# A change to a kernel

A Trainium2 kernel in raw Bass. Each change is traced through the code before it is run; then its result is given, and at the end why.

## The inputs

From the reference program:

~~~python
D_MODEL = 2048
BATCH = 1
SEQ = 256
DEPTH = 1
HEAD_DIM = 128
MOBA_HEADS = 8
MOBA_BLOCK = 256
MOBA_TOPK = 3
DSA_HEADS = 8
IDX_HEADS = 16
IDX_DIM = 64
DSA_TOPK_MAX = 256
D_FF = 4 * D_MODEL
ROPE_THETA = 10000.0
Q_CHUNK = 32
RMS_EPS = 1e-6
MOBA_W = MOBA_HEADS * HEAD_DIM
DSA_W = DSA_HEADS * HEAD_DIM
IN_SIZES = (3 * MOBA_W, 3 * DSA_W, IDX_HEADS * IDX_DIM, IDX_DIM, IDX_HEADS, D_MODEL, D_MODEL)
D_IN = 3 * MOBA_W + 3 * DSA_W + IDX_HEADS * IDX_DIM + IDX_DIM + IDX_HEADS + 2 * D_MODEL
MIX_WIDTH = D_MODEL
DSWA_HEADS = (MIX_WIDTH // 2) // HEAD_DIM
DSWA_CONFIGS = ((128, 1), (512, 4), (2048, 16))
ROT_DIM = HEAD_DIM // 4
ROPE_THETA_2 = 500000.0
MLA_HEADS = (MIX_WIDTH // 2) // HEAD_DIM
Q_LORA_RANK = 512
KV_LORA_RANK = 512
QK_NOPE_DIM = 128
QK_ROPE_DIM = 64
V_HEAD_DIM = 128
D_FF_2 = 4 * D_MODEL
Q_BLOCK = 128
NORM_EPS = 1e-6
NEG_INF = -1e30
A_WIDTH = DSWA_HEADS * HEAD_DIM
IN_COLS = 3 * A_WIDTH + Q_LORA_RANK + KV_LORA_RANK + QK_ROPE_DIM
def setup_inputs(seed=0):
    out = dict(first_inputs(seed))
    for name, value in second_inputs(seed + 1).items():
        if name != "x":
            out[name + "_2"] = value
    return out
def setup_inputs(seed=0):
    import zlib
    import numpy as np
    out = dict(_drawn_inputs(seed))
    spreads = {}
    factors = {'g_pre_mix': 2.67,
     'g_post_mix': 4.01,
     'g_pre_ffn': 6.216,
     'g_post_ffn': 5.18,
     'q_latent_norm_2': 8.0,
     'kv_latent_norm_2': 2.726,
     'norm_attn_post_2': 4.732,
     'norm_mlp_pre_2': 4.114,
     'norm_mlp_post_2': 4.998}
    for name, (base, spread) in spreads.items():
        noise = np.random.default_rng([zlib.crc32(name.encode()), seed]).standard_normal(out[name].shape)
        drawn = base * np.exp(spread * noise) if base else spread * noise
        out[name] = __import__('jax').numpy.asarray(drawn.astype(out[name].dtype))
    for name, factor in factors.items():
        out[name] = (out[name] * factor).astype(out[name].dtype)
    return out
~~~

## The kernel

This version passes the check below. Parts that the changes do not touch are left out, as marked.

~~~python
from collections import deque
from contextlib import ExitStack
import numpy as np
import concourse.bass as bass
from concourse import mybir
ALU = mybir.AluOpType
ACT = mybir.ActivationFunctionType
F32 = mybir.dt.float32
F32R = mybir.dt.float32r
I32 = mybir.dt.int32
AX_X = mybir.AxisListType.X
D = 2048
# ... lines 13 to 29 left out
SLABS = {
# ... lines 31 to 68 left out
def plan():
# ... lines 70 to 95 left out
    ada = [("a", c, j) for c in (3 * D, 3 * D + 1024, 2 * D, 2 * D + 1024, 4 * D, 4 * D + 1024) for j in range(8)]
# ... lines 97 to 104 left out
    kind, name, i = event
# ... lines 106 to 116 left out
def raw_slots(events):
    until = {5: events.index(("g", "kA@2", 0)), 3: events.index(("g", "qA", 0))}
    last, uses, out = {i: -1 for i in range(RAW + RAW_EARLY)}, [0] * (RAW + RAW_EARLY), []
    for n in range(len(events)):
# ... lines 121 to 123 left out
        out.append((i, uses[i], last[i]))
        last[i] = n
    return out
class Signal:
    counting = True
    def __init__(self, sem):
        self.sem, self.n, self.at = sem, 0, {}
    def tick(self, *keys):
        self.n += 1
        for k in keys:
            assert self.at.get(k, self.n) == self.n, k
            self.at[k] = self.n
        return self.sem, 1
    def __call__(self, key):
        return self.sem, 1 if Signal.counting else self.at[key]
# ... lines 139 to 144 left out
    def wait_ge(self, sem, value):
        return None
def work_of(items, engine):
    for item in items:
        if item[0] not in ("PE", "ACT", "DVE"):
# ... lines 150 to 152 left out
class Unmet:
    def __init__(self, eng):
        self.eng, self.seen = eng, {}
    def wait_ge(self, sem, value):
        if self.seen.get(sem, 0) < value:
            self.seen[sem] = value
            self.eng.wait_ge(sem, value)
# ... lines 160 to 180 left out
        super().__init__(eng)
        self.dma_start, self.memset = eng.dma_start, eng.memset
def segments(task):
    kind = task[0]
    if kind == "rope":
# ... lines 186 to 192 stand in the diff
    events = plan()
    items, pieces, parts = [], [], {}
    side, held, pending, tiles = deque(), deque(), [], deque()
    at = {"pos": 0, "ring": 0, "done": None}
    slots = [None] * RING
    def add(*item):
        items.append(item)
    def later(*task):
        side.append([task, 0])
    def steps(k=1):
        while k > 0 and side:
            task, i = side[0]
            if i == segments(task):
                side.popleft()
                continue
            side[0][1] += 1
            add("seg", task, i)
            k -= 1
    def finish(*task):
        while any(t == task for t, _ in side):
            steps(1)
    def drain():
        while side:
            steps(1)
    def split_piece(n, j, room=None, only=()):
        _, name, i = events[n]
        width = 128 if tall(name) else SLABS[name][2]
        chunk = slab_chunks(name)[i]
        if room is None:
            slot, before = at["ring"] % RING, slots[at["ring"] % RING]
            slots[slot] = len(pieces)
            at["ring"] += 1
        else:
            slot, before = room, at["done"]
        parts.setdefault(n, []).append(len(pieces))
        add(*only, "split", len(pieces))
        pieces.append({"n": n, "ks": chunk[j], "width": width, "w": width * len(chunk[j]),
                       "c": sum(width * len(q) for q in chunk[:j]), "slot": slot, "before": before,
                       "last": j == len(chunk) - 1})
    def split(n, room=None):
        if n < len(events) and events[n][0] == "g" and n not in parts:
            for j in range(len(slab_chunks(events[n][1])[events[n][2]])):
                split_piece(n, j, room and room[j])
    def ada(n):
        add("ada", n)
        return [n] if events[n][2] == {"s": 15, "p": 3, "a": 7}[events[n][0]] else []
    def colsum(n):
        add("colsum", n)
        if events[n][0] == "s":
# ... lines 242 to 244 left out
            for p in pairs:
                later("turnx", p)
    def flush():
        for n in pending:
            colsum(n)
        pending.clear()
    def products():
        while held:
            add("product", held.popleft())
    def evac(name, t, b):
        if (t, b) == (0, 0) and name in FIRST_EVAC:
            finish(*FIRST_EVAC[name])
        add("evac", name, t, b)
        if name in PRODUCTS:
            held.append((name, t, b))
            if len(held) > 1 and (t, b) != (1, 1):
                add("product", held.popleft())
    def run(name, rate=1, head=None, tail=None, room=None, begin=0, end=None, within=None):
        i, total = begin, len(slab_chunks(name))
        width = SLABS[name][2]
        while i < (end or total):
            n = at["pos"]
            assert events[n] == ("g", name, i), (events[n], name, i)
            nb = max(1, width // 512)
            pace = rate[i] if isinstance(rate, tuple) else rate
            hooks = {(0, nb - 1): lambda: steps((pace + 1) // 2)}
            if within:
                hooks[1, 0] = within
            many = 1
            if head is not None and i == 0:
                many, hooks = 3, head
            if tail is not None and i == total - 3:
                many, hooks = 3, tail
            for j in range(many):
                split(n + j)
            nx, sums = n + many, []
            while nx < len(events) and events[nx][0] != "g":
                if events[nx][2] == 0:
                    flush()
                    for m in sums:
                        colsum(m)
                    sums = []
                sums += ada(nx)
                nx += 1
            if hooks is not tail and hooks is not head:
                split(nx)
                if tail is not None and i == total - 4:
                    split(nx + 1, room)
            at["pos"] = nx
            if "begin" in hooks:
                hooks["begin"]()
# ... lines 296 to 298 left out
            ps = [p for m in range(n, n + many) for p in parts[m]]
            while tiles:
                add("tilelow", *tiles.popleft())
            if width < 128:
                add("thin", name, ps)
                at["done"] = ps[-1]
            elif tall(name):
                add("tile", name, ps, i)
                at["done"] = ps[-1]
                add("tileout", name, i)
# ... lines 309 to 319 stand in the diff
                            at["done"] = ps[-1]
                        if (t, b, "out") in hooks:
                            hooks[t, b, "out"]()
                        elif i + many == total:
                            evac(name, t, b)
                        if (t, b) in hooks:
                            hooks[t, b]()
                        if (t, b) == (0, nb - 1):
                            for m in due:
                                colsum(m)
                            due.clear()
            for m in due + late:
                colsum(m)
            pending.extend(sums)
            if hooks is head:
                split(nx)
            if hooks is not tail:
                steps(pace // 2)
            i += many
    def turn(c, t, k0):
        add("turn", c, t, k0)
        add("high", c, t, k0)
        add("low", c, t, k0)
    def tail_hooks(c, name):
        def early():
            products()
            split(at["pos"], [("HT", 1, 0), ("HT", 1, 1)])
        def second_early():
            split(at["pos"] + 1, EARLY_ROOM[c])
        def last_first():
            add("total", c, 0)
            products()
            add("total2", c, 0)
            update(c, 0, 0, 4)
        def first():
            add("total", c, 0)
            add("total2", c, 0)
            update(c, 0, 0, 4 if c == 0 else 2)
        def norm():
            add("ACT", "evac", name, 1, 0)
            add("norm", c, 0)
            add("DVE", "evac", name, 1, 0)
        def within():
            if c == 0:
                split_piece(at["pos"] + 2, 0, only=("ACT",))
# ... lines 365 to 382 stand in the diff
            add("update", c, t, i)
    def after(c, name):
        n = at["pos"]
        def second():
            for k0 in (0, 2, 4):
                turn(c, 1, k0)
        def normed_second():
            add("norm", c, 1)
        def products_in():
            products()
            update(c, 1, 2, 4)
            split(n + 3)
# ... lines 395 to 400 stand in the diff
            add("PE", "turn", c, 0, 4)
            add("ACT", "turn", c, 0, 4)
            add("ACT", "high", c, 0, 4)
            add("total", c, 1)
            add("DVE", "low", c, 0, 4)
# ... lines 406 to 412 stand in the diff
            add("ACT", "high", c, 0, 4)
            add("ACT", "total", c, 1)
            add("DVE", "split", parts[n + 2][0])
            add("DVE", "low", c, 0, 4)
            add("total2", c, 1)
# ... lines 418 to 434 stand in the diff
                if not tall(f"{f}u{g}{s}"):
                    later("gm", f, g, s)
            for s in range(2):
                hooks = None
                if (g, s) == (3, 1):
                    drain()
                    hooks = tail_hooks(1 if f == "f" else 3, f"{f}d31")
                run(f"{f}d{g}{s}", tail=hooks, room=[("M", 0) if f == "f" else ("HT", 0, 0), ("HT", 0, 1)])
            if g == 1 and f == "f":
                add("row", f, 1)
                later("srow", f)
                later("rot")
    def sums(n, dve=True):
        if dve:
            add("ada", n)
        add("rowvec", n)
    add("xsquare", 0)
    add("xnorm", 0)
# ... lines 453 to 460 left out
    add("xnorm", 1)
    add("xq", 0, 1)
    colsum(3)
    add("xturn", 0)
    split_piece(4, 0, only=("ACT",))
    add("xhalves", 0)
    add("DVE", "split", parts[4][0])
    split_piece(4, 1)
    add("xq", 1, 1)
    add("bank", "qi@0", parts[4], 0, 0, True, True)
    evac("qi@0", 0, 0)
# ... lines 472 to 474 left out
    evac("qi@0", 0, 1)
    sums(6)
    split(7)
    for b in range(2):
        add("bank", "qi@0", parts[4], 1, b, True, True)
        evac("qi@0", 1, b)
    at["done"] = parts[4][-1]
# ... lines 482 to 486 left out
    split_piece(10, 0)
    colsum(9)
    add("xhalves", 1)
    split_piece(10, 1)
    for b in range(2):
        add("bank", "qB@0", parts[7], 1, b, True, False)
    at["done"] = parts[7][-1]
    at["pos"] = 10
    for q in range(2):
# ... lines 496 to 498 left out
        if q == 0:
            run("qi@1", end=1, within=lambda: finish("turnx", X_TILES.index((PHASES[1], 2))))
        flush()
        finish("turnx", X_TILES.index((PHASES[q + 1], 2)))
# ... lines 503 to 505 left out
    later("ki")
    later("index")
# ... lines 508 to 513 left out
    later("attention", "B")
# ... lines 515 to 517 left out
    later("attention", "A")
# ... lines 519 to 521 left out
    finish("attention", "A")
    add("row", "mix", 0)
    run("ga0")
    run("ya0")
    later("mix", 0)
    run("ga1")
    finish("mix", 0)
    run("ya1")
    add("row", "mix", 1)
    later("mix", 1)
    later("srow", "mix")
# ... lines 533 to 537 left out
    later("latents")
    run("kr2")
    run("q2")
    finish("latents")
# ... lines 542 to 544 left out
    later("kr")
    later("attention", "M")
# ... lines 547 to 550 left out
    later("attention", "D")
    add("row", "att", 0)
    for s in range(2):
        run(f"ob{s}", 2)
    finish("attention", "D")
# ... lines 556 to 563 stand in the diff
    return events, items, pieces
LATE = (1, 2)
EARLY_ROOM = ([("M", 3), ("M", 5)], [("M", 1), ("M", 3)], [("M", 1), ("U", 1, 0)])
PRODUCTS = {"fd30": (1, 0), "fd31": (1, 1), "oa0": (2, 0), "oa1": (2, 1), "gd30": (3, 0), "gd31": (3, 1)}
def build(nc, stream, vecs, rows, consts, masks, x_in, pos_in, out):
# ... lines 569 to 573 left out
    def signal(name):
        made.append(Signal(sem(name)))
# ... lines 576 to 608 left out
    RN = sb("RN", [128, 2])
    bank = [ctx.enter_context(nc.psum_tensor(f"ps{i}", [128, 512], F32)) for i in range(8)]
# ... lines 611 to 613 left out
    pos_landed, ln_in, stored, ones_set = sem("pos_in"), sem("ln_in"), sem("stored"), sem("ones_set")
    row_in = [sem(f"row{i}_in") for i in range(6)]
    gemm, turned, score, value = signal("gemm"), signal("turned"), signal("score"), signal("value")
    colsum, rowvec = signal("colsum"), signal("rowvec")
    hi, evac_a, high, scaled = signal("hi"), signal("evac_a"), signal("high"), signal("scaled")
# ... lines 619 to 622 left out
    evac_v, halves, roped, stat = signal("evac_v"), signal("halves"), signal("roped"), signal("stat")
    maxed, recip, prob, picked = signal("maxed"), signal("recip"), signal("prob"), signal("picked")
    weighed, silu, angle, product = signal("weighed"), signal("silu"), signal("angle"), signal("product")
    mixed, xnew, rowed, affine = signal("mixed"), signal("xnew"), signal("rowed"), signal("affine")
    diagonal, across, spread = signal("diagonal"), signal("across"), signal("spread")
# ... lines 628 to 673 left out
        kind = stage(name)
        if kind == "down":
            return b == 0 and (name[:2] == "ob" or name[2] == "0")
        return kind in ("first", "gate", "up") or (kind == "m" and b == 0)
# ... lines 678 to 681 left out
    def in_m(name):
        nb = max(1, SLABS[name][2] // 512)
# ... lines 684 to 742 left out
    def turn_place(task, seg):
        kind = task[0]
        if kind == "turnx":
            k, nk = X_TILES[task[1]]
            return task, 5 + task[1] % 2, k, HT[:, k:k + nk]
        if kind == "gm":
            k = 8 * task[3] + 2 * seg
            return (*task, seg), 4 + seg, 2 * seg, U[:, k:k + 2]
        if kind == "mix":
            d = U[:, 8 + 2 * seg:10 + 2 * seg] if task[1] == 0 else HT[:, 2 * seg:2 * seg + 2]
            return (*task, seg), 4 + seg, 2 * seg, d
        if kind == "latents":
# ... lines 755 to 758 left out
    def turn_keys(task, seg):
        kind, k = task[0], turn_place(task, seg)[2]
        if kind == "turnx":
            return [("h", 0, k + i, t) for i in range(X_TILES[task[1]][1]) for t in range(2)]
        if kind == "gm":
            return [("u", task[1], task[2], 8 * task[3] + k + i) for i in range(2)]
        if kind == "mix":
            return [("mix", 8 * task[1] + k + i) for i in range(2)]
        if kind == "latents":
            return [("lat", k + i) for i in range(2)]
        return [("h", task[1] + 1, k + i, t) for i in range(2) for t in range(2)]
    def arrived(n):
        i, turn, _ = place[n]
        return landed[i], 16 * turn
# ... lines 773 to 776 left out
    def acc_width(n):
        kind, q, _ = events[n]
        return {"p": 256, "a": 1024}.get(kind) or 256 * (PHASES[q + 1] - PHASES[q])
    def mods_key(n):
        kind, c, _ = events[n]
# ... lines 782 to 791 left out
    def sync(e):
        e.dma_start(VT[:, :], vecs).then_inc(vec_in, 16)
        e.dma_start(X[:, 0, :], x_in[0, 0:128, :]).then_inc(x_landed[0], 16)
        for n, (off, w) in enumerate(offs):
            if n in (3, 4):
                a = slice(1024 * (n - 3), 1024 * (n - 3) + 1024)
# ... lines 798 to 800 left out
                if events[m][0] == "p":
                    e.wait_ge(*rowvec(m))
                if not both_by_pe(m):
                    e.wait_ge(*read_last(m))
            src = stream[off:off + 128 * w].rearrange("(p n) -> p n", p=128)
# ... lines 806 to 816 stand in the diff
        e.memset(ONES[:, :], 1.0).then_inc(ones_set, 1)
        e.wait_ge(*rowvec(9))
        e.dma_start(CT[:, C_COS:C_N], consts[:, C_COS:C_N]).then_inc(table_in, 16)
        e.dma_start(CAUS[:, :], masks[0]).then_inc(caus_in, 16)
        e.wait_ge(*halves(("o", "B", 7)))
# ... lines 822 to 828 left out
        e.wait_ge(*product(("wo1", 1, 1)))
        e.dma_start(Mu(4, 2), rows[R_GT2].partition_broadcast(128)).then_inc(row_in[R_GT2], 16)
        e.wait_ge(*rowed("mix"))
# ... lines 832 to 835 left out
        e.wait_ge(*product(("oa1", 1, 1)))
        e.dma_start(Mu(4, 2), rows[R_NMP].partition_broadcast(128)).then_inc(row_in[R_NMP], 16)
    def tensor(e):
        free = {b: () for b in range(8)}
        def bank_mm(name, ps, t, b, first, last):
            width, k0, k1 = SLABS[name][2:]
            nb, bw = max(1, width // 512), min(width, 512)
# ... lines 843 to 846 left out
            for p in ps:
                H, L = piece_memory(p)
                ks = pieces[p]["ks"]
                for j, k in enumerate(ks):
# ... lines 851 to 854 left out
                    done = (t, b) == (1, nb - 1) and k == ks[-1]
# ... lines 856 to 861 left out
                    if done or end:
                        ins.then_inc(*gemm.tick(*([("piece", p)] if done else []), *([(name, t, b)] if end else [])))
            if last:
                free[2 * t + b] = [evacuated(name, t, b)]
        def thin(name, ps):
# ... lines 867 to 870 left out
            for p in ps:
# ... lines 872 to 883 left out
                ins.then_inc(*gemm.tick(("piece", p), *([(name, 0, 0)] if p == ps[-1] else [])))
            free[0] = [(evac_a, (name, 0, 0))]
        def tile(name, ps, i):
# ... lines 887 to 889 left out
            for p in ps:
# ... lines 891 to 900 left out
                ins.then_inc(*gemm.tick(("piece", p), *([(name, i)] if p == ps[-1] else [])))
# ... lines 902 to 916 left out
        def column_sums(n):
            e.wait_ge(ones_set, 1)
            if events[n][0] == "p":
# ... lines 920 to 932 left out
                ins.then_inc(*colsum.tick((n, 1)))
                free[7] = [(mods, mods_key(n))]
                return
            if not by_rows(n):
# ... lines 937 to 941 left out
                ins.then_inc(*colsum.tick((n, 1)))
                free[4] = [(mods, mods_key(n))]
                return
            for i in range(2):
# ... lines 946 to 948 left out
                e.matmul(bank[4 + i][:, :], ONES[:, :], ACC[:, 512 * i:512 * i + 512], start=True,
                         stop=True).then_inc(*colsum.tick((n, i)))
                free[4 + i] = [(summed, (n, i))]
        def pair(task, seg, src, ready):
# ... lines 953 to 961 left out
            if task[0] in ("gm", "mix"):
# ... lines 963 to 965 left out
        def x_turn(p):
# ... lines 967 to 976 left out
            ins.then_inc(*turned.tick(("turnx", p)))
            if p < 2:
                free[5] = free[6] = [(halves, ("h", 0, k + nk - 1, 1))]
            else:
                free[b] = [(scaled, ("turnx", p, 0))]
# ... lines 982 to 998 left out
        def turn(c, t, k0):
            b = 4 + k0 // 2
            for s, k in free[b]:
                e.wait_ge(*s(k))
            s, q = ready_to_turn(c, t, k0 // 4)
            e.wait_ge(*s(q))
            for k in range(k0, k0 + 2):
                col = 128 * (k - k0)
# ... lines 1007 to 1013 stand in the diff
            e.wait_ge(*diagonal(1))
            ins = e.matmul(bank[7][:, 0:256], ONES[:, :], DIAG, start=True, stop=True)
            ins.then_inc(*across.tick("g"))
            free[7] = [(spread, "g")]
# ... lines 1018 to 1026 left out
        def ki(task, seg):
            if seg == 0:
                thin_turned("kiwi", 80)
        def kr(task, seg):
            if seg == 0:
                thin_turned("kr2", 64)
        def index(task, seg):
            if seg == 1:
                for s, k in free[7]:
                    e.wait_ge(*s(k))
                e.wait_ge(*roped(("ki", 2)))
# ... lines 1038 to 1043 left out
            if seg >= 2 and 0 <= g < 8:
                for i in range(2):
                    r, B = slice(64 * i, 64 * i + 64), bank[5 + i]
# ... lines 1047 to 1062 left out
        def attention(task, seg):
# ... lines 1064 to 1068 left out
            if rope_key and seg == 1:
                for s, k in free[7]:
                    e.wait_ge(*s(k))
                e.wait_ge(*roped(("kr", 1)))
                for t in range(2):
                    ins = e.transpose(bank[7][0:64, 256 + 128 * t:384 + 128 * t], KI[:, t, 0:64], idn)
                ins.then_inc(*turned.tick("kr"))
                free[7] = [(copied, "kr")]
# ... lines 1077 to 1079 left out
            if 0 <= h < 8:
# ... lines 1081 to 1088 left out
                free7.append((halves, ("o", A, h)))
# ... lines 1090 to 1099 left out
            if 0 <= h < 8:
# ... lines 1101 to 1105 left out
                if rope_key:
                    e.wait_ge(*copied(("qr", A, h)))
                    e.wait_ge(*copied("kr"))
# ... lines 1109 to 1115 left out
            if 0 <= h < 8:
# ... lines 1117 to 1126 left out
                if rope_key:
                    for s, k in free[7]:
                        e.wait_ge(*s(k))
                    for t in range(2):
                        ins = e.transpose(bank[7][0:64, 256 + 128 * t:384 + 128 * t], uq(t)[:, h, 128:192], idn)
                    ins.then_inc(*turned.tick(("qr", A, h)))
                    free7.append((copied, ("qr", A, h)))
# ... lines 1134 to 1140 stand in the diff
            elif kind == "thin":
                thin(*what)
            elif kind == "tile":
                tile(*what)
            elif kind == "colsum":
                column_sums(*what)
            elif kind == "rowvec":
                row_vec(*what)
            elif kind == "xturn":
# ... lines 1150 to 1157 stand in the diff
        tmp = [None]
        ztile = [None] * 4
        def split(p):
            n, before = pieces[p]["n"], pieces[p]["before"]
            H, _ = piece_memory(p)
            c, w = pieces[p]["c"], pieces[p]["w"]
            e.wait_ge(*arrived(n))
            if before is not None:
                e.wait_ge(*gemm(("piece", before)))
            e.activation(H, raw[place[n][0]][:, c:c + w], ACT.Copy).then_inc(*hi.tick(p))
        def x_square(i):
            a = slice(0, 2048) if i == 0 else slice(1024 * i - 1024, 1024 * i)
# ... lines 1170 to 1172 left out
        def x_norm(t):
            e.wait_ge(*stat(("x", t)))
# ... lines 1175 to 1179 left out
        def float_out(task, seg, scale, shift):
# ... lines 1181 to 1184 left out
            nk = X_TILES[task[1]][1] if task[0] == "turnx" else 2
# ... lines 1186 to 1193 left out
            e.activation(d[:, :, 0, :], f, ACT.Copy).then_inc(*high.tick(key))
            tmp[0] = halves, turn_keys(task, seg)[-1]
        def x_quarter(p, t):
            k, nk = X_TILES[p]
            e.wait_ge(*stat(("rx", t)))
            if p > 1:
                e.wait_ge(*turned(("turnx", p - 2)))
            e.activation(x_part(p, t), X[:, t, 128 * k:128 * k + 128 * nk], ACT.Identity,
                         scale=RS[:, t:t + 1]).then_inc(*xq.tick((p, t)))
        def row_copy(n):
            w = 512 if events[n][1] else 256
            if n > 3:
                e.wait_ge(*colsum((3, 1)))
            e.wait_ge(*rowvec(n))
            e.activation(FIRST_ROW[:, 0:w], bank[4][0:1, 0:w], ACT.Copy).then_inc(*copied.tick(("row", n)))
        def x_halves(p):
            key, b, k, d = turn_place(("turnx", p), 0)
            e.wait_ge(*mods(("av", 1, k)))
            e.wait_ge(*turned(key))
            for i in range(2):
                if i:
                    e.wait_ge(*affine_v((p, 1)))
                e.activation(d[:, i, 0, :], bank[5 + i][:, 0:256], ACT.Identity, scale=AV[:, 1, k + i:k + i + 1],
                             bias=AV[:, 0, k + i:k + i + 1]).then_inc(*high.tick((key, i)))
# ... lines 1218 to 1224 left out
        def turn_const(task, seg):
            key, b, _, d = turn_place(task, seg)
            e.wait_ge(*turned(key))
            e.activation(d[:, :, 0, :], bank[b][:, :].rearrange("p (k n) -> p k n", k=2), ACT.Copy,
                         scale=1.0 if task[0] == "gm" else 0.5).then_inc(*high.tick(key))
        def turn_latents(task, seg):
# ... lines 1231 to 1238 left out
            e.wait_ge(*stat("lat"))
            e.activation(RS[:, 0:4], RS[:, 0:4], ACT.Sqrt).then_inc(*root.tick("lat"))
            e.wait_ge(*stat("rlat"))
# ... lines 1242 to 1246 left out
        def normed(c, i):
            a = slice(512 * i, 512 * i + 512)
            e.wait_ge(*stat(("rn", c, 0)))
# ... lines 1250 to 1255 left out
        def turn(c, t, k0):
            b = 4 + k0 // 2
            f = cl_float(t, k0)
            e.wait_ge(*turned(("cl", c, t, k0)))
            if (t, k0) == (0, 0) and tmp[0] is not None:
                e.wait_ge(*tmp[0][0](tmp[0][1]))
            if k0 == 0 and t == 1:
                e.wait_ge(squared.sem, squared.n)
            if k0 == 4:
                e.wait_ge(*picked("db"))
            if c:
                e.wait_ge(*halves(("h", c, k0, t)))
            for k in range(2):
                kw = dict(scale=cl_scale(c, k0 + k))
                if c == 0:
                    kw["bias"] = AV[:, 2, k0 + k:k0 + k + 1]
                a = slice(128 * k, 128 * k + 128)
                ins = e.activation(f[:, a], bank[b][:, a], ACT.Identity, **kw)
                ins.then_inc(*scaled.tick(("cl", c, t, k0) if k else ("cl", c, t, k0, 0)))
            if (t, k0) == (0, 2):
                tmp[0] = halves, ("h", c + 1, 2, 0)
        def higher(c, t, k0):
            e.wait_ge(*scaled(("cl", c, t, k0)))
            f = cl_float(t, k0).rearrange("p (k n) -> p k n", k=2)
            e.activation(HT[:, k0:k0 + 2, 0, 128 * t:128 * t + 128], f, ACT.Copy).then_inc(*high.tick(("cl", c, t, k0)))
        def update(c, t, i):
            a = slice(512 * i, 512 * i + 512)
            if c == 0:
                e.wait_ge(*xnew((c, t, i)))
                e.activation(xn(c, t)[:, a], X[:, t, a], ACT.Square,
                             accum_out=SS[:, 8 + 4 * t + i:9 + 4 * t + i]).then_inc(*tail_sq.tick((c, t, i)))
        def factor(c):
            for t in range(2):
                e.wait_ge(*xnew((c, t, 3)))
# ... lines 1290 to 1293 left out
            e.wait_ge(*stat(("n", c)))
            e.activation(RN[:, :], RN[:, :], ACT.Sqrt).then_inc(*root.tick(("n", c)))
        def norm(c, t):
            e.wait_ge(*stat(("n", c, t)))
            e.activation(RS[:, t:t + 1], RS[:, t:t + 1], ACT.Sqrt).then_inc(*root.tick(("n", c, t)))
        def total(c, t):
            e.wait_ge(*stat(("tot", c, t)))
# ... lines 1301 to 1306 left out
        def ki(task, seg):
# ... lines 1308 to 1310 left out
            for t in range(2):
                p = bank[7][:, 128 * t:128 * t + 80]
                e.activation(KI[:, t, 0:64], p[:, 0:64], ACT.Copy).then_inc(*copied.tick(("ki", t)))
                ins = e.activation(WI[:, t, :], p[:, 64:80], ACT.Copy, scale=IDX_SCALE)
                ins.then_inc(*copied.tick(("thin", "kiwi") if t else ("wi", t)))
        def kr(task, seg):
            if seg == 0:
                e.wait_ge(*turned(("thin", "kr2")))
                e.wait_ge(*stat(("rn", 1)))
# ... lines 1320 to 1322 left out
        def index(task, seg):
# ... lines 1324 to 1343 left out
        def attention(task, seg):
# ... lines 1345 to 1350 left out
            if rope_key and seg == 1:
                e.wait_ge(*turned("kr"))
                e.wait_ge(*halves(("h", 2, 4, 1)))
                e.activation(RT[0:64, 256:512], bank[7][0:64, 256:512], ACT.Copy).then_inc(*copied.tick("kr"))
                return
            h = step - 3
            if 0 <= h < 8:
# ... lines 1358 to 1363 left out
                e.activation(U[:, U0[A] + h, 0, :], bank[7][:, 0:256], ACT.Copy).then_inc(*high.tick(("o", A, h)))
# ... lines 1365 to 1397 left out
        def evac(name, t, b):
# ... lines 1399 to 1426 left out
            elif kind == "up":
                dst = m2(2 * int(name[3]))[:, t, 512 * b:512 * b + 512]
                kw = {}
                if late_factor(name):
                    e.wait_ge(*stat(("rn", late_factor(name))))
# ... lines 1432 to 1435 left out
            else:
                kw = {}
                if late_factor(name):
                    e.wait_ge(*stat(("rn", late_factor(name))))
# ... lines 1440 to 1448 left out
        def tile_out(name, i):
# ... lines 1450 to 1456 left out
            e.activation(d[:, 0, :], z, ACT.Copy).then_inc(*high.tick(key))
# ... lines 1458 to 1504 left out
    def vector(e):
        tmp = [None]
        freed = [None]
        def split(p):
            n = pieces[p]["n"]
            H, L = piece_memory(p)
            c, w = pieces[p]["c"], pieces[p]["w"]
            e.wait_ge(*hi(p))
            e.tensor_tensor(L, raw[place[n][0]][:, c:c + w], H.bitcast(F32), ALU.subtract).then_inc(*lo.tick(p))
        def ada(n):
# ... lines 1515 to 1518 left out
            for t, k in enumerate(ks):
# ... lines 1520 to 1525 left out
                if k == 0 or (kind == "p" and both_by_pe(n - 1) and t == 0):
                    e.wait_ge(*silu("c"))
                    if freed[0] is not None:
                        e.wait_ge(*colsum((freed[0], 1)))
# ... lines 1530 to 1544 left out
        def column_sums(n):
            kind, col, _ = events[n]
            part, half = col // D, col % D // 1024
            freed[0] = n
            if by_rows(n):
                g = Mu(4, 2)
                e.wait_ge(row_in[R_GT1 if part == 2 else R_GT2], 16)
                for i in range(2):
                    dst = g[:, 1024 * half + 512 * i:1024 * half + 512 * i + 512]
                    e.wait_ge(*colsum((n, i)))
                    e.tensor_tensor(dst, bank[4 + i][:, :], dst, ALU.add).then_inc(*summed.tick((n, i)))
                return
            e.wait_ge(*colsum((n, 1)))
# ... lines 1558 to 1566 left out
        def mean(r, ss, width, key):
            e.tensor_scalar(r, ss, 1.0 / width, EPS, ALU.mult, ALU.add).then_inc(*stat.tick(key))
        def x_norm(t):
            e.wait_ge(*squared(("x", 2 * t)))
            if t:
                e.tensor_tensor(SS[:, 1:2], SS[:, 1:2], SS[:, 2:3], ALU.add).then_inc(*stat.tick("x sum"))
                e.wait_ge(*stat("x sum"))
            mean(RS[:, t:t + 1], SS[:, t:t + 1], D, ("x", t))
            e.wait_ge(*root(("x", t)))
            e.reciprocal(RS[:, t:t + 1], RS[:, t:t + 1]).then_inc(*stat.tick(("rx", t)))
        def low_out(task, seg):
# ... lines 1578 to 1580 left out
            e.wait_ge(*high(key))
# ... lines 1582 to 1584 left out
        def x_halves(p):
# ... lines 1586 to 1589 left out
            for i in (1, 0):
                if i == 0:
                    e.wait_ge(*high((key, 0)))
                e.tensor_scalar(TMP[:, 256 * i:256 * i + 256], bank[5 + i][:, 0:256], AV[:, 1, k + i:k + i + 1],
                                AV[:, 0, k + i:k + i + 1], ALU.mult, ALU.add).then_inc(*affine_v.tick((p, i)))
            for i in range(2):
                e.wait_ge(*affine_v((p, 0)))
                e.wait_ge(*high((key, i)))
# ... lines 1598 to 1600 left out
        def turn_const(task, seg):
            key, b, _, d = turn_place(task, seg)
            e.wait_ge(*high(key))
# ... lines 1604 to 1606 left out
        def turn_latents(task, seg):
# ... lines 1608 to 1613 left out
            e.reciprocal(RS[:, 0:4], RS[:, 0:4]).then_inc(*stat.tick("rlat"))
        def normed(c, t, i):
            a = slice(512 * i, 512 * i + 512)
            e.wait_ge(*stat(("rn", c, t)))
# ... lines 1618 to 1622 left out
        def rope_part(name, z, heads, half, cos, sin, seg):
# ... lines 1624 to 1629 left out
            for i in range(2):
                x2 = v[:, :, (1 - i) * half:(2 - i) * half]
                sv = sin(t)[:, i * half:(i + 1) * half].unsqueeze(1).to_broadcast([128, step, half])
                e.tensor_tensor(f[:, :, i * half:(i + 1) * half], x2, sv, ALU.mult).then_inc(*roped.tick((name, seg, i)))
# ... lines 1634 to 1650 left out
        def rope(task, seg):
# ... lines 1652 to 1657 left out
            if name in ("uq", "q2", "k2"):
                e.wait_ge(*angle("rot"))
# ... lines 1660 to 1669 left out
        def ki(task, seg):
# ... lines 1671 to 1675 left out
            e.wait_ge(*roped(("ki", 1)))
            e.tensor_copy(KI[:, :, 64:128], KI[:, :, 0:64]).then_inc(*roped.tick(("ki", 2)))
        def kr(task, seg):
            e.wait_ge(*copied(("thin", "kr2")))
            e.wait_ge(*angle("rot"))
# ... lines 1681 to 1721 left out
        def index(task, seg):
# ... lines 1723 to 1746 left out
                e.tensor_scalar(S, S, SENT, -NEG, ALU.is_equal, ALU.mult).then_inc(*picked.tick("is"))
# ... lines 1748 to 1751 left out
        def attention(task, seg):
# ... lines 1753 to 1758 left out
            if 0 <= h < 8:
                u = U0[A] + h
                e.wait_ge(*high(("o", A, h)))
# ... lines 1762 to 1785 left out
        def scale_row(task, seg):
            f = task[1]
            e.wait_ge(row_in[R_GPM if f == "mix" else R_GPF], 16)
            e.wait_ge(*summed((row_sums[f], 1)))
            e.tensor_tensor(Mu(4, 2), Mu(4, 2), Mu(6, 2), ALU.mult).then_inc(*rowed.tick(f))
        def weigh(name, s, t, b, dst, src):
            c = 0 if name[0] == "w" else PRODUCTS[name][0]
            g = Mu(6 if c == 2 else 4, 2)[:, 1024 * s + 512 * b:1024 * s + 512 * b + 512]
            if c < 2:
                e.wait_ge(*rowed("f" if c else "mix"))
# ... lines 1796 to 1798 left out
            e.tensor_tensor(dst, src, g, ALU.mult).then_inc(*product.tick((name, t, b)))
        def product_of(key):
# ... lines 1801 to 1803 left out
        def evac(name, t, b):
# ... lines 1805 to 1824 left out
            elif kind == "m" and late_factor(name):
                e.wait_ge(*stat(("rn", late_factor(name))))
# ... lines 1827 to 1842 left out
            else:
# ... lines 1844 to 1847 left out
                elif kind == "add_out":
                    k = ({"o": f"ob{s}"}.get(name[0], f"{name[:2]}2{s}"), t, b)
# ... lines 1850 to 1855 left out
        def tile_out(name, i):
# ... lines 1857 to 1861 left out
            if late_factor(name):
                e.wait_ge(*spread("g"))
# ... lines 1864 to 1866 left out
        def tile_low(name, i):
            key, z, d = tile_place(name, i)
            e.wait_ge(*high(key))
            e.tensor_tensor(d[:, 1, :], z, d[:, 0, :].bitcast(F32), ALU.subtract).then_inc(*halves.tick(key))
        def total(c, t):
            e.wait_ge(*squared((products_of(c)[1], t, 1)))
            e.tensor_reduce(RS[:, 2 + t:3 + t], SS[:, 4 * t:4 * t + 4], AX_X, ALU.add).then_inc(*stat.tick(("sum", c, t)))
            e.wait_ge(*stat(("sum", c, t)))
            mean(RS[:, 4 + t:5 + t], RS[:, 2 + t:3 + t], D, ("tot", c, t))
        def total_end(c, t):
            e.wait_ge(*root(("tot", c, t)))
            e.reciprocal(RS[:, 4 + t:5 + t], RS[:, 4 + t:5 + t]).then_inc(*stat.tick(("ry", c, t)))
        def update(c, t, i):
            a = slice(512 * i, 512 * i + 512)
            e.wait_ge(*stat(("ry", c, t)))
            e.wait_ge(*product((products_of(c)[i // 2], t, i % 2)))
            e.scalar_tensor_tensor(X[:, t, a], m4(UY[c])[:, t, a], RS[:, 4 + t:5 + t], X[:, t, a], ALU.mult,
                                   ALU.add).then_inc(*xnew.tick((c, t, i)))
        def factor(c):
            e.wait_ge(*tail_sq((c, 1, 3)))
# ... lines 1887 to 1897 stand in the diff
            e.wait_ge(*tail_sq((c, t, 3)))
            e.tensor_reduce(RS[:, 6 + t:7 + t], SS[:, 8 + 4 * t:12 + 4 * t], AX_X, ALU.add).then_inc(*stat.tick(("nsum", c, t)))
            e.wait_ge(*stat(("nsum", c, t)))
            mean(RS[:, t:t + 1], RS[:, 6 + t:7 + t], D, ("n", c, t))
            e.wait_ge(*root(("n", c, t)))
            e.reciprocal(RS[:, t:t + 1], RS[:, t:t + 1]).then_inc(*stat.tick(("rn", c, t)))
            for i in range(2):
                normed(c, t, i)
        def low(c, t, k0):
            d, k = slice(128 * t, 128 * t + 128), slice(k0, k0 + 2)
            f = cl_float(t, k0).rearrange("p (k n) -> p k n", k=2)
            e.wait_ge(*high(("cl", c, t, k0)))
# ... lines 1910 to 1913 left out
        row_sums = {"mix": max(n for n, ev in enumerate(events) if ev[0] == "a" and ev[1] // D == 2),
                    "f": max(n for n, ev in enumerate(events) if ev[0] == "a" and ev[1] // D == 5)}
        c = VT[:, V_C:V_C + 16]
        e.wait_ge(*silu_exp("c"))
        e.tensor_scalar(TMP[:, 0:16], TMP[:, 0:16], 1.0, None, ALU.add).then_inc(*silu.tick(0))
        e.wait_ge(*silu(0))
        e.reciprocal(TMP[:, 0:16], TMP[:, 0:16]).then_inc(*silu.tick(1))
# ... lines 1921 to 1932 stand in the diff
            elif kind in stages:
                stages[kind](*what)
    Signal.counting = True
    for program in (sync, gpsimd, scalar, vector, tensor):
        program(Tally())
# ... lines 1938 to 1957 left out
def shape_constants():
# ... lines 1959 to 1961 left out
    for half, c, s in ((64, C_COS, C_SIN), (32, C_ICOS, C_ISIN)):
        inv = np.power(f(10000.0), -np.arange(half, dtype=f) / f(half)).astype(f)
        ang = (np.arange(T, dtype=f)[:, None] * inv[None, :]).astype(f).astype(np.float64)
        co, si = np.cos(ang).astype(f), np.sin(ang).astype(f)
        for t in range(2):
            r = slice(128 * t, 128 * t + 128)
            ct[:, c + half * t:c + half * t + half] = co[r]
            ct[:, s + 2 * half * t:s + 2 * half * t + half] = -si[r]
            ct[:, s + 2 * half * t + half:s + 2 * half * t + 2 * half] = si[r]
# ... lines 1971 to 1978 left out
def kernel(**inputs):
# ... lines 1980 to 1991 left out
    for ev in plan():
        parts.append(np.concatenate([a[w][0, 128 * k:128 * k + 128, c0:c0 + width]
# ... lines 1994 to 2006 left out
~~~

## The check

Each version is built for the chip and then run in the instruction-level simulator with its race detector on. The run must end, and the outputs must be finite and agree with the reference within bounds. A version can fail by a data race, a semaphore race, a deadlock, NaN or inf, wrong values, a read of memory that it has not written, or a refusal by the build. The simulator fills memory that was never written with NaN and refuses most reads of bytes that still belong to an earlier tile.

## Change 1, to the kernel above

~~~diff
--- before.py
+++ after.py
@@ -186,7 +186,7 @@
         return {"qi": 4, "q2": 2, "k2": 2, "uq": 2}.get(task[1], 4)
     if kind == "attention":
         return 13 if task[1] == "M" else 12
-    return {"rot": 5, "turnx": 1, "ki": 2, "kr": 2, "index": 21, "mix": 4, "srow": 1, "gm": 4, "latents": 5,
+    return {"rot": 5, "turnx": 1, "ki": 2, "kr": 2, "index": 21, "mix": 4, "srow": 1, "spread": 1, "gm": 4, "latents": 5,
             "rest": 5}[kind]
 FIRST_EVAC = {"qA": ("index",), "gb0": ("attention", "B"), "v2": ("attention", "M")}
 def work_order():
@@ -309,11 +309,15 @@
                 tiles.append((name, i))
                 steps((pace + 1) // 2)
             else:
+                rounds = hooks.get("rounds", 0)
+                for b in range(nb if rounds else 0):
+                    add("bank", name, ps[:rounds], 0, b, i == 0, False)
                 for t in range(2):
                     for b in range(nb):
-                        cut, between = hooks.get((t, b, "within"), (0, None))
-                        if cut:
-                            add("bank", name, ps[:cut], t, b, i == 0, False)
+                        done = 0 if t else rounds
+                        cut, between = hooks.get((t, b, "within"), (done, None))
+                        if cut > done:
+                            add("bank", name, ps[done:cut], t, b, i == 0 and not done, False)
                             between()
                         add("bank", name, ps[cut:], t, b, i == 0 and not cut, i + many == total)
                         if (t, b) == (1, nb - 1):
@@ -365,18 +369,27 @@
             turn(c, 0, 0)
             if c == 0:
                 add("ACT", "evac", name, 1, 1)
-            turn(c, 0, 2)
-            if c in LATE:
-                for j in range(2):
-                    split_piece(at["pos"] + 2, j, only=("ACT",))
+                turn(c, 0, 2)
+                return
+            add("ACT", "evac", name, 1, 0)
+            add("turn", c, 0, 2)
+            add("high", c, 0, 2)
+            update(c, 0, 2, 4)
+            add("low", c, 0, 2)
+            for j in range(2):
+                split_piece(at["pos"] + 2, j, only=("ACT",))
+        def out_late():
+            add("DVE", "evac", name, 1, 0)
+            products()
+            held.append((name, 1, 0))
         def out():
             add("DVE", "total", c, 1)
             add("DVE", "evac", name, 1, 1)
         hooks = {"begin": early, (0, 0): second_early, (0, 1): first}
         if c == 3:
-            return {(0, 1): last_first}
+            return {(0, 1): last_first, (1, 0): products}
         if c in LATE:
-            return {**hooks, (1, 0): lambda: update(c, 0, 2, 4), (1, 1, "within"): (2 if c == 1 else 3, within)}
+            return {**hooks, (1, 0, "out"): out_late, (1, 1, "within"): (2 if c == 1 else 3, within)}
         return {**hooks, (1, 0, "out"): norm, (1, 1, "within"): (5, within), (1, 1, "out"): out}
     def update(c, t, i0, i1):
         for i in range(i0, i1):
@@ -395,6 +408,8 @@
         def factors():
             steps(1)
             add("factor", c)
+            if c == 2:
+                add("DVE", "diagonal")
         if c in LATE:
             lows = parts[n + 2]
             add("DVE", "split", lows[0])
@@ -406,7 +421,7 @@
             add("DVE", "split", lows[1])
             add("total2", c, 1)
             update(c, 1, 0, 2)
-            head = {(0, 1, "within"): (3, second), (0, 1): products_in, (1, 0): factors}
+            head = {"rounds": 4, (0, 1, "within"): (5, second), (0, 1): products_in, (1, 0): factors}
         else:
             add("PE", "turn", c, 0, 4)
             add("ACT", "turn", c, 0, 4)
@@ -418,17 +433,18 @@
             split_piece(n + 2, 1)
             update(c, 1, 0, 4)
             add("norm", c, 1)
-            head = {(0, 1): second, (1, 0): lambda: (steps(1), split(n + 3))}
+            head = {"rounds": 4, (0, 1): second, (1, 0): lambda: (steps(1), split(n + 3))}
+        if c == 2:
+            side.appendleft([("spread",), 0])
         side.appendleft([("rest", c), 0])
         run(name, head=head)
         finish("rest", c)
+        finish("spread")
     def ffn(f, c):
         for g in range(4):
             for s in range(2):
                 if g == 0 and s == 0:
                     after(c, f"{f}u00")
-                    if c in LATE:
-                        add("spread")
                     add("row", f, 0)
                 else:
                     run(f"{f}u{g}{s}")
@@ -556,8 +572,8 @@
     for s in range(2):
         run(f"oa{s}", tail=tail_hooks(2, "oa1") if s else None, room=[("M", 0), ("HT", 0, 1)])
     ffn("g", 2)
+    products()
     add("total", 3, 1)
-    products()
     add("total2", 3, 1)
     update(3, 1, 0, 4)
     assert at["pos"] == len(events) and not side
@@ -806,11 +822,11 @@
             e.dma_start(raw[i][:, 0:w], src).then_inc(landed[i], 16)
         view = out.rearrange("a (t p) n -> p (a t) n", p=128)
         for t in range(2):
-            for half in range(2):
-                a = slice(1024 * half, 1024 * half + 1024)
-                e.wait_ge(*xnew((3, t, 2 * half + 1)))
+            for i0, i1 in ((0, 2), (2, 4)) if t == 0 else ((0, 2), (2, 3), (3, 4)):
+                a = slice(512 * i0, 512 * i1)
+                e.wait_ge(*xnew((3, t, i1 - 1)))
                 e.dma_start(view[:, t, a], X[:, t, a]).then_inc(stored, 16)
-        e.wait_ge(stored, 64)
+        e.wait_ge(stored, 80)
     def gpsimd(e):
         e.dma_start(CT[:, 0:C_COS], consts[:, 0:C_COS]).then_inc(const_in, 16)
         e.dma_start(POS[:, :], pos_in).then_inc(pos_landed, 16)
@@ -1007,7 +1023,7 @@
                 ins = e.transpose(bank[b][:, col:col + 128], xn(c, t)[:, 128 * k:128 * k + 128], idn)
             ins.then_inc(*turned.tick(("cl", c, t, k0)))
             free[b] = [(scaled, ("cl", c, t, k0))]
-        def spread_factors():
+        def spread_factors(task, seg):
             for s, k in free[7]:
                 e.wait_ge(*s(k))
             e.wait_ge(ones_set, 1)
@@ -1134,7 +1150,7 @@
             if free7:
                 free[7] = free7
         tasks = {"turnx": turn_x, "gm": turn_u, "mix": turn_mix, "latents": turn_latents, "rest": turn_rest, "ki": ki,
-                 "kr": kr, "index": index, "attention": attention}
+                 "kr": kr, "index": index, "attention": attention, "spread": spread_factors}
         for kind, *what in work_of(items, "PE"):
             if kind == "bank":
                 bank_mm(*what)
@@ -1150,8 +1166,6 @@
                 x_turn(*what)
             elif kind == "turn":
                 turn(*what)
-            elif kind == "spread":
-                spread_factors()
             elif kind == "seg" and what[0][0] in tasks:
                 tasks[what[0][0]](*what)
     def scalar(e):
@@ -1887,11 +1901,13 @@
             mean(RN[:, :], SS[:, 8:16:4], D, ("n", c))
             e.wait_ge(*root(("n", c)))
             e.reciprocal(RN[:, :], RN[:, :]).then_inc(*stat.tick(("rn", c)))
-        def spread_factors():
+        def diagonal_factors():
             e.wait_ge(const_in, 16)
+            e.wait_ge(*stat(("rn", 2)))
             for t in range(2):
                 e.tensor_scalar(DIAG[:, 128 * t:128 * t + 128], idn, RN[:, t:t + 1], None,
                                 ALU.mult).then_inc(*diagonal.tick(t))
+        def spread_factors(task, seg):
             e.wait_ge(*across("g"))
             e.tensor_copy(RB, bank[7][:, 0:256]).then_inc(*spread.tick("g"))
         def norm(c, t):
@@ -1921,12 +1937,12 @@
         e.wait_ge(*silu(1))
         e.tensor_tensor(c, c, TMP[:, 0:16], ALU.mult).then_inc(*silu.tick("c"))
         tmp[0] = silu, "c"
-        stages = {"split": split, "factor": factor, "spread": lambda: spread_factors(), "ada": ada, "colsum": column_sums, "xnorm": x_norm, "evac": evac, "product": product_of,
+        stages = {"split": split, "factor": factor, "diagonal": diagonal_factors, "ada": ada, "colsum": column_sums, "xnorm": x_norm, "evac": evac, "product": product_of,
                   "total": total, "total2": total_end, "update": update, "norm": norm, "low": low, "xhalves": x_halves, "tileout": tile_out,
                   "tilelow": tile_low}
         tasks = {"turnx": low_out, "gm": turn_const, "mix": turn_const, "latents": turn_latents, "rest": turn_rest,
                  "ki": ki, "kr": kr, "index": index, "attention": attention, "rot": rotary, "rope": rope,
-                 "srow": scale_row}
+                 "srow": scale_row, "spread": spread_factors}
         for kind, *what in work_of(items, "DVE"):
             if kind == "seg":
                 tasks[what[0][0]](*what)
~~~

### Trace

1. Hunks in order.
 - `segments`: the task "spread" gets 1 segment.
 - `run`: a "rounds" hook emits `ps[:rounds]` for t=0 on every b first; `cut` then starts from `done`.
 - `tail_hooks`, c in (1, 2): ACT evac (1,0) moves behind `turn(c,0,0)`, `update(c,0,2,4)` moves into `within`, and `out_late` is new. For c=3, `products` is added at (1,0).
 - `after`: "diagonal" follows "factor" for c=2; heads get rounds 4, and the cut goes from 3 to 5; "spread" becomes a side task.
 - `ffn`: the old "spread" item is removed.
 - Ending: `products()` goes before `add("total", 3, 1)`.
 - Output: five DMAs, final wait 80.
 - PE, DVE: spread becomes a segment; DVE splits `diagonal_factors` from it.

2. Does the rounds loop multiply each piece exactly once with one start per bank? With `many = 3` and two pieces per event (`parts[n + 2]` is indexed 0 and 1), ps has 6 pieces.
 LATE head: (0,0) `ps[:4]` first=True, (0,1) `ps[:4]` first=True, then t=0 b=0: done=4, cut=4, so no extra item; `ps[4:]` with `not cut` False gives first=False. At t=0 b=1, cut=5>4: `ps[4:5]` with `i == 0 and not done` False, `second`, `ps[5:]` first=False.
 At t=1, done=0 and cut=0, so all six go with first=True. For a tail, rounds=0 and the old arithmetic returns. Each piece occurs once per (t, b).

3. Do interleaved groups disturb each other in PSUM? Outputs go to bank 2t+b (`free[2 * t + b]`), so rounds alternate banks 0 and 1. The Trainium skill's PSUM page says `first_mm` clears bits only over its own 2 KiB bank and quadrants, so bank 1's start cannot touch bank 0's partial sum. The group remains additive.

4. Can a piece's memory be released too early? `done = (t, b) == (1, nb - 1) and k == ks[-1]` ticks ("piece", p) only on the last of the four visits. Rounds only move t=0 visits earlier, so a reuse through `before` still waits for the last read. Each piece still meets (0,0) before (0,1).

5. Does round data exist when read? Pieces 0 and 1 are split in `early`, 2 and 3 in `second_early`, before the turn work. A consistent reading gives each piece one k: k 0..3 come from turns (0,0) and (0,2), and k 4,5 from turn (0,4), already in the queues before `run`. `second` now follows piece 4 rather than piece 2 in bank (0,1); it makes the t=1 columns, first needed at t=1. Bank_mm's own operand waits are left out, though their per-piece order is preserved.

6. Does delaying ACT evac (1,0) form a cycle? DVE: evac (1,0), product (0,1), then `low(c,0,0)`. ACT: `turn(c,0,0)`, high, evac (1,0), turn (0,2). Suppose DVE evac needs ACT evac: ACT first needs PE's turn, which waits for `xnew((c,0,0))` from `first`, earlier on DVE. PE's `ps[:cut]` of bank (1,1) uses pieces split at the start of that step. ACT's turn waits `halves(("h", c, k0, t))`, an older generation. If ACT evac instead needs DVE evac, that is already ahead on DVE. Either direction ends in finished work.

7. Can the delayed evac overwrite turn (0,0)'s float? ACT's turn waits `squared` only for `k0 == 0 and t == 1`, while (0,0) uses the `tmp` guard, so the squares' output matches the t=1 float. All t=1 turns come in `second`, after both squares, and that wait takes the current `squared.n`. The (0,0) float is under a different guard, and in the c=0 branch ACT evac (1,1) already sits between these same two turns. The suspicion closes.

8. Products and updates. `held` at (1,0): product (0,0) was popped at (0,1), leaving (0,1); `products()` emits it, then (1,0) is appended. At (1,1) the exception in `evac` prevents a pop, and `products_in` emits (1,0) and (1,1). `update(c,0,2,4)` waits `product` for (0,0) and (0,1) of the second slab, both ahead on DVE. `total(c,1)` waits for squared (1,1), which ACT issues after (1,0); ACT is strict FIFO by the skill's TensorE page. For c=3, each product is emitted once: (1,0) in the hook, (1,1) at the end.

9. Is spread placed before its use? For c=2 the queue front is "rest" (5 segments), then "spread". `factors` takes rest 0; events i=3..6 take rest 1..4 at (0,1); event 7 takes spread, and `finish("spread")` covers any remainder. With events of two k, event 3 needs k 6,7 = rest 0 and event 7 needs rest 4, so each arrives in time. `tile_out` waits `spread("g")`; the tall slabs run later.

10. Ordering inside spread. `factor` ticks `stat(("rn", c))`; `diagonal_factors` waits `stat(("rn", 2))` before reading RN, the same-engine wait that the VectorE page requires. PE waits `diagonal(1)`, writes bank 7, ticks across; DVE waits across, copies and ticks spread; `free[7]` holds it. `diagonal` sits in `stages`, the segment in both `tasks`. ACT's dispatcher is left out; `srow` already is a segment with only DVE work, so it faces the same lookup.

11. Is DIAG overlapped by rest's temporaries now that it is written before them? DIAG and RB are bare names whose definition is left out. The old version set no `tmp` guard after PE's read of DIAG, which speaks against the shared TMP region. No printed line shows an overlap.

12. Output. Waits are `xnew((3,0,1))`, `(3,0,3)`, `(3,1,1)`, `(3,1,2)`, `(3,1,3)`, slices 1024, 1024, 1024, 512, 512 columns: full coverage; 5×16 = 80, so the last wait means everything has landed.

13. Weighing: loop, queue orders and counts close. The riskiest new access is the early DIAG write from RN; its RN side closes on `e.wait_ge(*stat(("rn", 2)))` and its reader on `e.wait_ge(*diagonal(1))`, while its placement is unseen. The forecast is a pass, with a data race on that buffer as the main alternative.

Verdict before the run: it passes the check (chance of passing: 77 in 100).

### Result

The version passed the check. It also gave the right result on a Trainium2 chip.

## Why change 1 passed

A near version failed with a data race:

~~~text
RaceCondition: Single-core race (core 0)
READ(RN) without proper synchronization with prior op WRITE(RN) which is DVE instruction #1753, but this READ is only synchronized with DVE instructions through #1752.
Prior Instruction I-8244 : DVE Reciprocal wait:S[s_root]>=13 out=[dt.float32@RN_set:[[2, 128], [1, 2]]] in=[dt.float32@RN_set:[[2, 128], [1, 2]]]  update:S[s_stat]++1
[cut]
~~~

From that version to this one:

~~~diff
--- before.py
+++ after.py
@@ -1904,4 +1904,5 @@
         def diagonal_factors():
             e.wait_ge(const_in, 16)
+            e.wait_ge(*stat(("rn", 2)))
             for t in range(2):
                 e.tensor_scalar(DIAG[:, 128 * t:128 * t + 128], idn, RN[:, t:t + 1], None,
~~~

The easiest place to break is the new "diagonal" stage. `factors` issues it right after `add("factor", c)`, and `factor` ends with `e.reciprocal(RN[:, :], RN[:, :]).then_inc(*stat.tick(("rn", c)))`. The first DVE instruction of `diagonal_factors` then reads `RN[:, t:t + 1]` as a scalar. Only `e.wait_ge(*stat(("rn", 2)))` orders that read behind the write.

The near version lacks exactly that line; its other wait there, `const_in`, covers only the constants. Its message names the write, `DVE Reciprocal` on `RN` with `s_stat` incremented, as #1753, while the read is synchronized only through #1752.

The deciding rule comes from the VectorE skill page and the message agrees: the pipeline DRAIN does not make a same-engine read-after-write safe, so a semaphore wait or an explicit drain is needed.

Before this change the read had no such wait, but "spread" was issued after the whole slab `gu00`. ACT's wait on `("rn", 2)` in that slab's evacuation, followed by a DVE wait on that evacuation, likely covered it; the DVE wait's line is left out.

After DIAG, `diagonal(1)`, `across("g")` and `spread("g")` order PE, the copy and the readers. The rounds give each piece one visit per bank, and five stores meet the wait of 80.

The trace in hindsight. Step 10 decided it: it quoted the `("rn", 2)` wait before the RN read and gave the same-engine rule, which the near version's message confirms. On recheck, two clauses are false, without harm to their steps. Step 4 says that rounds only move t=0 visits earlier, but the bank 0 visits of pieces 4 and 5 now come behind the bank 1 visits of pieces 0 to 3; the release tick stays at the last t=1 visit. Step 6 says that the pieces of `ps[:cut]` are split at the start of that step, but `run` already splits the first two tail events one step earlier, at `i == total - 4`. The 6 pieces, the four visits, the product order, the five rest segments and 5×16 = 80 recount correctly where lines are printed.

Steps 2, 5 and 9 lean on the left-out `slab_chunks`, though `lows[0]` and `lows[1]` support two pieces per event. Step 6 assumed what the left-out `ready_to_turn` returns, step 10 left ACT's dispatcher open, and step 11 left DIAG's placement open. The simulator pass settles the deadlock and lookup doubts and shows no race on DIAG there; the chip run gave the right result.

To carry over. When a DVE read is moved to directly behind the DVE instruction that writes its scalar operand, check for a wait on that writer's own semaphore tick, because waits in the work that used to lie between may have been the only ordering.
